# A change to a kernel

A Trainium2 kernel in raw Bass. Each change is traced through the code before it is run; then its result is given, and at the end why.

## The inputs

From the reference program:

~~~python
D_MODEL = 2048
BATCH = 1
SEQ = 256
DEPTH = 1
DEC_BATCH = 8
DEC_SEQ = 8
PAST_LEN = 1024
PAGE_SIZE = 128
N_HEADS = 16
HEAD_DIM = 64
KV_HEADS = 4
NSA_WIDTH = N_HEADS * HEAD_DIM
KV_WIDTH = KV_HEADS * HEAD_DIM
ROT_DIM = HEAD_DIM // 4
ROPE_THETA = 500000.0
L_CMP = 32
STRIDE = 16
CMP_R = L_CMP // STRIDE
CMP_HIDDEN = 128
L_SEL = 64
SEL_RATIO = L_SEL // STRIDE
SEL_INNER = (L_SEL - L_CMP) // STRIDE + 1
TOP_N = 16
WINDOW = 512
WIN_QB = 128
SEL_QB = 32
SGU_WIDTH = D_MODEL // 2
SGU_GROUPS = 8
SGU_GROUP_DIM = SGU_WIDTH // SGU_GROUPS
CHUNK = 128
MIX_WIDTH = NSA_WIDTH + SGU_WIDTH
IN_COLS = NSA_WIDTH + 6 * KV_WIDTH + 3 * N_HEADS + 2 * SGU_WIDTH
N_MEM = 256
MEM_HEADS = 4
MEM_HEAD_DIM = 128
MEM_WIDTH = MEM_HEADS * MEM_HEAD_DIM
N_GROUPS = 4
EXPERTS_PER_GROUP = 4
N_EXPERTS = N_GROUPS * EXPERTS_PER_GROUP
TOP_K_IN_GROUP = 2
EXPERT_FF = 512
EPS = 1e-6
NEG_INF = -1e30
BIG = 1e9
kernel_name = 'nsa_gmlp_hybrid_step'
~~~

The reference program's inputs, by name, type and shape:

~~~text
x_prompt: float32 [1, 256, 2048]
x_sample: float32 [8, 8, 2048]
cache_cmp_k: float32 [1, 80, 128, 4, 64]
cache_cmp_v: float32 [1, 80, 128, 4, 64]
cache_sel_k: float32 [1, 80, 128, 4, 64]
cache_sel_v: float32 [1, 80, 128, 4, 64]
cache_win_k: float32 [1, 8, 512, 4, 64]
cache_win_v: float32 [1, 8, 512, 4, 64]
cache_mem_k: float32 [1, 8, 256, 4, 128]
cache_mem_v: float32 [1, 8, 256, 4, 128]
page_table: int32 [8, 8]
mem_prompt: float32 [1, 256, 2048]
w_in: float32 [1, 2048, 4656]
g_attn_norm: float32 [1, 2048]
pe_cmp_k: float32 [1, 32, 64]
w_cmp_k1: float32 [1, 2048, 128]
w_cmp_k2: float32 [1, 128, 64]
pe_cmp_v: float32 [1, 32, 64]
w_cmp_v1: float32 [1, 2048, 128]
w_cmp_v2: float32 [1, 128, 64]
g_sgu_v: float32 [1, 1024]
w_sgu: float32 [1, 8, 128, 128]
b_sgu: float32 [1, 8, 128]
g_nsa_out: float32 [1, 1024]
g_sgu_out: float32 [1, 1024]
w_out: float32 [1, 2048, 2048]
g_mem_norm: float32 [1, 2048]
g_mem_src: float32 [1, 2048]
w_mem_q: float32 [1, 2048, 512]
w_mem_k: float32 [1, 2048, 512]
w_mem_v: float32 [1, 2048, 512]
w_mem_o: float32 [1, 512, 2048]
g_moe_norm: float32 [1, 2048]
w_router_group: float32 [1, 2048, 4]
w_router_expert: float32 [1, 2048, 16]
w_exp_gate: float32 [1, 16, 2048, 512]
w_exp_up: float32 [1, 16, 2048, 512]
w_exp_down: float32 [1, 16, 512, 2048]
g_final: float32 [2048]
~~~

## The kernel

This version passes the check below. Parts that the changes do not touch are left out, as marked.

~~~python
from contextlib import ExitStack, contextmanager
import concourse.bass as bass
import numpy as np
from concourse import mybir
F32 = mybir.dt.float32
I32 = mybir.dt.int32
ALU = mybir.AluOpType
ACT = mybir.ActivationFunctionType
AX = mybir.AxisListType.X
D = 2048
P = 128
KC = D // P
SEQ = 256
NB = 8
NT = 8
NS = NB * NT
# ... lines 17 to 20 left out
HD = 64
NG = 4
NJ = NH // NG
KVW = NG * HD
ROT = 16
STRIDE = 16
# ... lines 27 to 30 left out
NCP = NSUBP - 1
STRIDE_ROWS = PAGE // STRIDE
LSEL = 64
NBLK = PAST // LSEL
WIN = 512
SW = 1024
SG = 8
IN_COLS = 4656
IN_WIDE = 524
NMEM = 256
# ... lines 41 to 43 left out
NE = 16
FF = 512
# ... lines 46 to 48 left out
SCALE = HD ** -0.5
MSCALE = MD ** -0.5
Q_COLS = 1024
Z_COLS = IN_COLS - Q_COLS
# ... lines 53 to 59 stand in the diff
    rows = np.zeros((TILES, P))
    rows[0], rows[1] = p, P + p
    rows[2] = PAST + p % NT
# ... lines 63 to 70 left out
    parts = {
# ... lines 72 to 79 left out
        "block_id": np.tile(np.arange(NBLK), (P, 1)),
# ... lines 81 to 85 left out
        "rep": np.where(p[:, None] == bt[None, :] % NT, 1.0, 0.0),
        "same_b": np.where((p[:, None, None] // NT == np.arange(NB)[None, :, None])
                           & (p[:, None, None] % NT <= np.arange(NT)[None, None, :]), 1.0, 0.0),
# ... lines 89 to 101 stand in the diff
    at, off = {}, 0
    for k, v in parts.items():
# ... lines 104 to 109 left out
        self.sem, self.n, self.turn, self.eng = sem, 0, 0, None
# ... lines 111 to 113 left out
    def link(self, ins):
        self.n += 1
        ins.then_inc(self.sem, 1)
        self.eng.wait_ge(self.sem, self.turn + self.n)
    @contextmanager
    def loop(self, i, turns, per):
        start, self.turn = self.n, i * per
        yield
        assert self.n - start == per, self.n - start
        self.n, self.turn = start + turns * per, 0
def trunk(nc, A, out, scratch, const_at):
    top = ExitStack()
    with top:
        def sb(scope, name, shape, dt=F32):
            return scope.enter_context(nc.sbuf_tensor(name, shape, dt))
        kept_sems, phase_sems = [], []
        def sem(name, keep=False):
            handle = nc.alloc_semaphore(name=name)
            (kept_sems if keep else phase_sems).append(handle)
            return handle
# ... lines 134 to 137 left out
        bank2 = [top.enter_context(nc.psum_tensor(f"bank2_{i}", [P, 1024], F32)) for i in range(4)]
        bank = [bank2[i // 2][:, 512 * (i % 2):512 * (i % 2) + 512] for i in range(8)]
# ... lines 140 to 142 left out
        const = sb(top, "const", [P, n_const])
        def cst(name, **dims):
            a, n = const_at[name]
            v = const[:, a:a + n]
            return v.rearrange(dims.pop("to"), **dims) if dims else v
        ident = cst("ident")
# ... lines 149 to 152 left out
        gain_moe = sb(top, "gain_moe", [P, KC])
# ... lines 154 to 177 left out
        hT = in_scope.enter_context(nc.sbuf_tensor("hT", [P, KC, TOK], F32, side="right"))
        wbuf = [raw[:, :, :].rearrange("p u (c n) -> p (u c) n", n=512),
                in_scope.enter_context(nc.sbuf_tensor("w_in1", [P, KC * IN_WIDE], F32, side="right"))]
# ... lines 181 to 188 left out
        with ExitStack() as scope:
            mem_x = sb(scope, "mem_x", [P, 2, D])
            x0 = sb(scope, "x0", [P, TILES, D])
            hn = sb(scope, "hn", [P, 3, D])
# ... lines 193 to 199 left out
            first_loaded, gain_loaded, wv_loaded, const_loaded, pages_in, pages_cast, pages_spread = (sem(x) for x in (
# ... lines 201 to 203 left out
            NORMS = [(mem_x[:, r, :], P, mem_loaded[r], gain_src, hmT[:, :, r * P:(r + 1) * P], hn[:, r, :]) for r in range(2)] \
# ... lines 205 to 207 left out
            with nc.Block() as block:
                @block.sync
                def _(sp):
# ... lines 211 to 213 left out
                    sp.dma_start(mem_x[:, 1, :], A["mem_prompt"][0, P:2 * P]).then_inc(mem_loaded[1], 16)
                    for q in range(4):
                        sp.dma_start(wbuf[0][:, 4 * q:4 * q + 4, :], w_view("w_mem_k")[:, 4 * q:4 * q + 4, :]).then_inc(wk_loaded[q], 16)
                    for r in range(2):
                        sp.dma_start(x0[:, r, :], A["x_prompt"][0, r * P:(r + 1) * P, :]).then_inc(x_loaded[r], 16)
                    sp.dma_start(x0[0:NS, 2, :], A["x_sample"].rearrange("b t n -> (b t) n")).then_inc(x_loaded[2], 16)
                    sp.dma_start(gain_attn[:, :], A["g_attn_norm"][0].rearrange("(p c) -> p c", c=KC)).then_inc(gain_loaded, 16)
# ... lines 221 to 227 stand in the diff
                    sp.wait_ge(mem_made, 2)
                    for v in range(2):
                        load_in(sp, v, 0, 512)
                    sp.wait_ge(const_loaded, 16 * 5)
# ... lines 232 to 244 left out
                def _(dve):
                    own = dve_steps.on(dve)
                    def normalise(k):
                        src, rows, _, _, _, to = NORMS[k]
# ... lines 249 to 829 left out
                    def activate(turn):
                        heads, nk = heads_of(turn)
                        act.wait_ge(hid_added, turn + 1)
                        act.activation(hid[:, 0:heads * nk], hid[:, 0:heads * nk], ACT.Silu,
                                       bias=pe_bias[:, turn % 2:turn % 2 + 1]).then_inc(hid_ready, 1)
# ... lines 835 to 861 left out
                    def add(turn):
                        dve.wait_ge(hid_summed, turn + 1)
                        if turn:
                            dve.wait_ge(kv_made, turn)
                        if turn >= NB:
                            dve.tensor_copy(hid[:, 0:NG * NCP], bank[4 + turn % 2][:, 0:NG * NCP]).then_inc(hid_added, 1)
                            return
                        even, odd, _ = hid_banks(turn)
                        shared = shared_kept[:, :].rearrange("p (k m) -> p k m", m=HALF)
                        dve.wait_ge(hid_shared, turn + 1)
                        to = hid[:, 0:8 * NCS].rearrange("p (k n) -> p k n", n=NCS)
                        dve.tensor_tensor(to[:, :, 0:NCS:2], even.rearrange("p (k m) -> p k m", m=HALF), shared, ALU.add)
                        dve.tensor_tensor(to[:, :, 1:NCS:2], shared[:, :, 0:ODD], odd.rearrange("p (k m) -> p k m", m=ODD),
                                          ALU.subtract).then_inc(hid_added, 1)
# ... lines 876 to 1080 left out
                    def step(b, u, i, left):
                        for n, blocks in enumerate(PBLOCKS):
                            act.wait_ge(p_turned, b * 4 + n + 1)
                            full = [k for k, x in enumerate(blocks) if x[2] == P]
                            part = [k for k, x in enumerate(blocks) if x[2] < P]
                            for k in part:
                                act.copy(pT[0:NS, blocks[k][0], :], bank[6 + n % 2][0:NS, k * P:k * P + P])
                            a, z, slot = full[0], full[-1] + 1, blocks[full[0]][0]
                            act.copy(pT[:, slot:slot + z - a, :], bank[6 + n % 2][:, a * P:z * P].rearrange("p (k r) -> p k r", r=P)).then_inc(p_copied, 1)
                        if left > 1:
                            copy_keys(act, act.copy, 0, b + 2, range(4))
                        if left:
                            exps(b + 1, 1 - u)
                        if left > 1:
                            copy_keys(act, act.copy, 0, b + 2, range(4, 6))
                        if left:
                            act.wait_ge(o_made[u], i + 1)
                            values(b + 1)
# ... lines 1099 to 1162 left out
                    def step(b, u, i, left):
                        if left:
                            take(b + 1, 1 - u)
                            if left > 1:
                                queries(b + 2)
                                copy_keys(dve, dve.tensor_copy, 1, b + 2)
                            normalise(b + 1, 1 - u)
                        dve.wait_ge(o_made[u], i + 1)
                        for g in range(NG):
                            rows = slice(32 * g, 32 * g + 32)
                            ins = dve.tensor_copy(o_s[rows, b, :],
                                                  bank[3][rows, 256 + HD * (g % 2):256 + HD * (g % 2) + HD])
                        ins.then_inc(o_kept, 1)
                        if left:
                            compressed(b + 1)
# ... lines 1178 to 1501 left out
        experts = sb(top, "experts", [1, TURNS_MAX + 2], I32)
        ahead = sb(top, "ahead", [1, TURNS_MAX + 2], I32)
        rows_at = sb(top, "rows_at", [P, TURNS_MAX + 2], I32)
        token_of = sb(top, "token_of", [P, TURNS_MAX + 2])
        row_w = sb(top, "row_w", [P, TURNS_MAX + 2])
        w_r = const[:, P:P + KC * 32].rearrange("p (c n) -> p c n", n=32)
        ring_at = -(-nc.sbuf_base // 32) * 32
        W = sb(top, "W", [P, 3, KC * 512])
        ring = nc.alloc_sbuf_tensor_at("ring", [P, 5, KC * 512], F32, offset=ring_at)
        mixT_scope = top.enter_context(ExitStack())
# ... lines 1512 to 1534 stand in the diff
            ms_mix = sb(scope, "ms_mix", [P, TILES, 2])
# ... lines 1536 to 1555 left out
            ROWS = [P, P, NS]
            PARTS = [MH, MH, 2]
            SCORES = [bank2[2][:, :], bank2[3][:, :], bank[3]]
# ... lines 1559 to 1563 left out
            squared, scaled, rooted, normed, turned, drained, made, added = (sem("late_" + n) for n in (
                "squared", "scaled", "rooted", "normed", "turned", "drained", "made", "added"))
# ... lines 1566 to 1570 left out
            GAINS = [gain_mix, gain_mem, gain_moe]
# ... lines 1572 to 1578 stand in the diff
                @block.sync
                def _(sp):
# ... lines 1581 to 1583 left out
                    sp.dma_start(x[:, 0:2, :], A["x_prompt"][0].rearrange("(r p) n -> p r n", p=P)).then_inc(x_again, 16)
                    sp.dma_start(x[0:NS, 2, :], A["x_sample"].rearrange("b t n -> (b t) n")).then_inc(x_again, 16)
# ... lines 1586 to 1595 stand in the diff
                    sp.wait_ge(made, 9)
# ... lines 1597 to 1601 left out
                    for n in range(4):
                        sp.dma_start(w_o[:, :, 512 * n:512 * n + 512],
                                     A["w_mem_o"][0].rearrange("(c p) n -> p c n", p=P)[:, :, 512 * n:512 * n + 512]).then_inc(wo_loaded[n], 16)
                    sp.wait_ge(o_made, 3)
                    for e in range(2):
                        for q, load in enumerate(gate_loads(e)):
                            if e:
# ... lines 1609 to 1619 stand in the diff
                def _(pool):
# ... lines 1621 to 1623 left out
                def _(pe):
# ... lines 1625 to 1761 left out
                    def logits(r):
                        pe.wait_ge(drained, 24 + 4 * r + 4)
                        for c in range(KC):
# ... lines 1765 to 1771 stand in the diff
                    logits(1)
                    logits(2)
                @block.scalar
                def _(act):
# ... lines 1776 to 1801 left out
                    def exps(n):
                        act.wait_ge(max_ready, n + 1)
                        src = SCORES[n].rearrange("p (j k) -> p j k", k=NMEM)
# ... lines 1805 to 1843 left out
                def _(dve):
# ... lines 1845 to 1852 left out
                    def add(to, r, n):
                        cols = x[0:ROWS[r], r, 512 * n:512 * n + 512]
                        if r < 2:
                            dve.tensor_tensor(cols, to, cols, ALU.add).then_inc(added, 1)
                            return
                        dve.tensor_tensor(cols[:, 0:256], to[0:NS, 0:256], cols[:, 0:256], ALU.add)
                        dve.tensor_tensor(cols[:, 256:512], to[64:128, 0:256], cols[:, 256:512], ALU.add).then_inc(added, 1)
# ... lines 1860 to 1934 left out
                    for h in range(MH):
                        ins = dve.tensor_copy(o_mT[:, h, SEQ + 32:SEQ + 64].rearrange("p (b t) -> p b t", b=4),
# ... lines 1937 to 1951 left out
        with ExitStack() as scope:
            side = lambda scope, name, shape: scope.enter_context(nc.sbuf_tensor(name, shape, F32, side="right"))
            part = side(scope, "part", [P, TILES * P])
            PAIRS = 2 * TILES
# ... lines 1956 to 1958 left out
            oh = side(scope, "oh", [P, 3, TILES, 4])
            fl = side(scope, "fl", [P, 2, TILES, 4])
            m = side(scope, "m_", [P, 8, TILES])
# ... lines 1962 to 1968 stand in the diff
            total = side(scope, "total", [1, 2])
            owner = side(scope, "owner", [1, TURNS_MAX + 2, NE])
# ... lines 1971 to 1977 stand in the diff
            blank = side(scope, "blank", [P, TURNS_MAX + 2])
            token_at = side(scope, "token_at", [P, TURNS_MAX + 2])
            parts_kept = sem("r_parts_kept")
            logits_made, g_centred, g_exp, e_centred, e_exp, sel_ready, totals_made, rank_made, planes_ready, table_made = (
                sem("r_" + n) for n in ("logits_made", "g_centred", "g_exp", "e_centred", "e_exp", "sel_ready", "totals_made", "rank_made",
                                        "planes_ready", "table_made"))
            with nc.Block() as block:
# ... lines 1985 to 2019 left out
                def _(dve):
                    own = dve_steps.on(dve)
                    L = own.link
# ... lines 2023 to 2047 left out
                    for k in range(2):
                        ins = dve.tensor_tensor(sel[:, :, k, :].rearrange("p r (g j) -> p r g j", g=4),
# ... lines 2050 to 2053 left out
                    dve.tensor_tensor(both[:, :, :], both[:, :, :], wide(cst("valid"), NE), ALU.mult).then_inc(sel_ready, 1)
# ... lines 2055 to 2057 left out
                    L(dve.tensor_scalar(m[:, 6, :], m[:, 5, :], 1.0, None, ALU.add))
                    L(dve.tensor_tensor(m[:, 6, :], m[:, 6, :], m[:, 1, :], ALU.mult))
                    L(dve.reciprocal(wts[:, :, 0], m[:, 6, :]))
# ... lines 2061 to 2068 stand in the diff
                    L(dve.reduce_sum(start_at[:, :], prior[:, :, :], AX))
                    dve.wait_ge(rank_made, 1)
                    for r in range(TILES):
                        ins = dve.tensor_tensor(pick[:, 0, 2 * r:2 * r + 2, :], bank[1][:, NE * r:NE * r + NE].unsqueeze(1).to_broadcast([P, 2, NE]),
# ... lines 2073 to 2077 left out
                    dve.reduce_sum(rank[:, 0:2, :], pick[:, :, :, :], AX)
                    dve.reduce_sum(owner_f[:, :], owner[:, :, :], AX)
# ... lines 2080 to 2102 stand in the diff
                    L(dve.tensor_copy(row_w[:, :], table[:, 1, :]))
# ... lines 2104 to 2122 stand in the diff
            ms = side("f_ms", [P, TILES])
# ... lines 2124 to 2141 stand in the diff
                            sp.wait_ge(gu_used[q], turn)
                            sp.dma_start(dst, src, cond=(e > previous)).then_inc(u_loaded[q], 16)
                    def load_down(turn, e, previous):
                        for q, (dst, src) in enumerate(down_loads(e)):
                            sp.wait_ge(d_used[q], turn)
                            sp.dma_start(dst, src, cond=(e > previous)).then_inc(d_loaded[q], 16)
# ... lines 2148 to 2164 stand in the diff
                        dst = out["y_p"][0, r * P:(r + 1) * P] if r < 2 else out["y_s"].rearrange("b t n -> (b t) n")
                        sp.dma_start(dst, x[0:(P if r < 2 else NS), r, :]).then_inc(stored, 16)
                    sp.wait_ge(stored, 16 * TILES)
# ... lines 2168 to 2181 stand in the diff
                        gather(turn + 1)
                @block.tensor
# ... lines 2184 to 2271 stand in the diff
                            act.wait_ge(squared, k)
# ... lines 2273 to 2277 left out
                def _(dve):
# ... lines 2279 to 2337 stand in the diff
                        dve.wait_ge(squared, k + 1)
                        dve.tensor_scalar(ms[rows, r:r + 1], ms[rows, r:r + 1], 1.0 / D, EPS, ALU.mult, ALU.add).then_inc(scaled, 1)
# ... lines 2340 to 2356 left out
_SCRATCH = {"gates": (NS, 48), "hn": (SEQ + NS, D), "slots": ((3 * NE + 1) * P, 4), "moe_y": (2 * TILES * P, D)}
def kernel(**inputs):
# ... lines 2359 to 2363 left out
    const, const_at = shape_constants()
    arrays, args = {}, {}
    for name, value in list(inputs.items()) + [("const", const)]:
# ... lines 2367 to 2370 left out
    scratch = {n: nc.dram_tensor(f"scratch_{n}", shape, F32, kind="Internal").ap() for n, shape in _SCRATCH.items()}
# ... lines 2372 to 2374 left out
~~~

## The check

Each version is built for the chip and then run in the instruction-level simulator with its race detector on. The run must end, and the outputs must be finite and agree with the reference within bounds. A version can fail by a data race, a semaphore race, a deadlock, NaN or inf, wrong values, a read of memory that it has not written, or a refusal by the build. The simulator fills memory that was never written with NaN and refuses most reads of bytes that still belong to an earlier tile. The race detector takes semaphore waits and drains, with what follows from them, as order. Queue order serves between TensorE's matmuls and transposes, except in the row-tile case below; on another engine it does not order a compute instruction's write after an earlier compute instruction's read, whatever the distance. It also counts as data races, when nothing orders them, two engines on one PSUM bank and 32-partition quadrant, reads included; two matmuls from different row tiles of one tiling mode into one bank and quadrant; and two Pool instructions in which different Q7 cores both read or both write the same 16 partitions, the cores being counted from each operand's start partition. A wait on an engine's compute instruction covers its earlier compute instructions. Most reads of SBUF or PSUM bytes last written under another tensor's name are refused, padding included.

## Change 1, to the kernel above

~~~diff
--- before.py
+++ after.py
@@ -53,7 +53,9 @@
 C_KC, C_VC, C_KS, C_VS, C_KW, C_VW, C_G, C_U, C_V = 0, 256, 512, 768, 1024, 1280, 1536, 1584, 2608
 TILES = 3
 TOK = SEQ + NS
-TURNS_MAX = NE + 2 * (SEQ + NS) // NS
+UNIT = 32
+UNITS_EACH = TOK // UNIT
+TURNS_MAX = NE + 2 * TOK // UNIT
 BLANK = 1 << 20
 def shape_constants():
     p = np.arange(P)
@@ -89,13 +91,13 @@
         "valid": np.stack([np.ones(P), np.ones(P), (p < NS) * 1.0], 1),
         "token": np.stack([p, P + p, 2 * P + p], 1),
         "first": np.tile(4.0 - np.arange(4), (P, 1)),
-        "tile_over": np.tile(np.array([-1.0, NS, 2 * NS, 3 * NS, 4 * NS]), (P, 1)),
+        "tile_over": np.tile(np.array([-1.0] + [k * UNIT for k in range(1, UNITS_EACH)]), (P, 1)),
         "before": np.tile((np.arange(NE)[None, :] < np.arange(NE)[:, None]).reshape(1, -1) * 1.0, (P, 1)),
         "turn_no": np.tile(np.arange(TURNS_MAX + 2) * 1.0, (P, 1)),
-        "slot_no": np.tile(np.arange(P) % NS * 1.0, (P, 1)),
-        "half_row1": np.stack([2 * (r * P + p) + 1 for r in range(TILES) for k in range(2)], 1),
+        "slot_no": np.tile(np.arange(P) % UNIT * 1.0, (P, 1)),
+        "quarter_row1": np.stack([4 * (r * P + p) + 1 for r in range(TILES) for k in range(2)], 1),
         "lane_sum": np.where(p[:, None] % 32 == np.arange(20)[None, :], 1.0, 0.0),
-        "lane": (p // NS - 1)[:, None],
+        "lane": (p // UNIT - 1)[:, None],
         "page_of": np.where(p[:, None] == p[None, :] // STRIDE_ROWS, 1.0, 0.0),
         "row_of": (p % STRIDE_ROWS)[:, None],
     }
@@ -221,7 +223,7 @@
                     sp.dma_start(wbuf[1][:, :, :], w_view("w_mem_v")).then_inc(wv_loaded, 16)
                     sp.dma_start(const[:, GAP_END:], A["const"][:, GAP_END:]).then_inc(const_loaded, 16)
                     sp.dma_start(gain_mem[:, :], A["g_mem_norm"][0].rearrange("(p c) -> p c", c=KC)).then_inc(const_loaded, 16)
-                    sp.dma_start(gain_moe[:, :].rearrange("p (h c) -> p h c", h=2), A["g_moe_norm"][0].rearrange("(h p c) -> p h c", h=2, p=P)).then_inc(const_loaded, 16)
+                    sp.dma_start(gain_moe[:, :].rearrange("p (h c) -> p h c", h=4), A["g_moe_norm"][0].rearrange("(h p c) -> p h c", h=4, p=P)).then_inc(const_loaded, 16)
                     sp.dma_start(gain_mix[0:64, :], A["g_nsa_out"][0].rearrange("(p c) -> p c", c=KC)).then_inc(const_loaded, 16)
                     sp.dma_start(gain_mix[64:128, :], A["g_sgu_out"][0].rearrange("(p c) -> p c", c=KC)).then_inc(const_loaded, 16)
                     sp.dma_start(pages_T[:, :], A["page_table"].rearrange("(i u) n -> (u n) i", u=2), allow_slow_non_contiguous=True).then_inc(pages_in, 16)
@@ -1512,23 +1514,24 @@
         mixT = sb(mixT_scope, "mixT", [P, KC, TOK])
         wide_of = lambda k: W[:, k, :].rearrange("p (c n) -> p c n", n=512)
         wr_loaded, wr_padded, parts_made = (sem("r_" + n) for n in ("wr_loaded", "wr_padded", "parts_made"))
-        g_loaded, u_loaded, d_loaded, gu_used, d_used = ([sem(f"e_{n}{q}") for q in range(4)]
-                                                         for n in ("g_loaded", "u_loaded", "d_loaded", "gu_used", "d_used"))
+        g_loaded, g_copied, u_loaded, d_loaded, gu_used, d_used = ([sem(f"e_{n}{q}") for q in range(4)]
+                                                         for n in ("g_loaded", "g_copied", "u_loaded", "d_loaded", "gu_used", "d_used"))
         w_u = ring[:, 3, :].rearrange("p (c n) -> p c n", n=FF)
+        w_g = ring[:, 4, :].rearrange("p (c n) -> p c n", n=FF)
         w_d = W[:, 1, :].rearrange("p (c n) -> p c n", n=D)
-        def gate_unit(e):
-            return (e * 2 + 2) % 3 * 2
+        def gate_slot(e):
+            return e % 2 * 2
         quarter = lambda q: slice(4 * q, 4 * q + 4)
         def gate_loads(e):
-            g = A["w_exp_gate"][0, bass.ds(e, 1)].rearrange("o (h p c) f -> (o p) h c f", h=2, p=P)
-            w_g = ring[:, bass.ds(gate_unit(e), 1), :].rearrange("p o (c n) -> p (o c) n", n=FF)
-            return [(w_g[:, quarter(q), :], g[:, q // 2, quarter(q % 2), :]) for q in range(4)]
+            g = A["w_exp_gate"][0, bass.ds(e, 1)].rearrange("o (h p c) f -> (o p) h c f", h=4, p=P)
+            held = ring[:, bass.ds(gate_slot(e), 1), :].rearrange("p o (c n) -> p (o c) n", n=FF)
+            return [(held[:, quarter(q), :], g[:, q]) for q in range(4)]
         def up_loads(e):
-            up = A["w_exp_up"][0, bass.ds(e, 1)].rearrange("o (h p c) f -> (o p) h c f", h=2, p=P)
-            return [(w_u[:, quarter(q), :], up[:, q // 2, quarter(q % 2), :]) for q in range(4)]
+            up = A["w_exp_up"][0, bass.ds(e, 1)].rearrange("o (h p c) f -> (o p) h c f", h=4, p=P)
+            return [(w_u[:, quarter(q), :], up[:, q]) for q in range(4)]
         def down_loads(e):
-            d = A["w_exp_down"][0, bass.ds(e, 1)].rearrange("o (p c) n -> (o p) c n", c=4)
-            return [(w_d[:, q, :], d[:, q, :]) for q in range(4)]
+            d = A["w_exp_down"][0, bass.ds(e, 1)].rearrange("o (h p c) n -> (o p) h c n", h=2, p=P)
+            return [(w_d[:, q, :], d[:, q // 2, q % 2, :]) for q in range(4)]
         with ExitStack() as scope:
             hqT = sb(scope, "hqT", [P, MH, TOK])
             o_mT = sb(scope, "o_mT", [P, MH, TOK])
@@ -1572,7 +1575,7 @@
             hn_of = lambda kind, r: (hn_moe if kind == MOE else mix)[0:ROWS[r], r, :]
             def chunk_of(kind, r, c):
                 if kind == MOE:
-                    return hn_of(kind, r)[:, 1024 * (c // 8) + c % 8:1024 * (c // 8) + 1024:8]
+                    return hn_of(kind, r)[:, 512 * (c // 4) + c % 4:512 * (c // 4) + 512:4]
                 return hn_of(kind, r)[:, c:D:KC]
             T_BANKS = [(3, 7), (3, 7), (0, 1)]
             with nc.Block() as block:
@@ -1586,10 +1589,10 @@
                     sp.dma_start(w_blocks[1], w_out[:, :, 512:1024]).then_inc(block_loaded[0], 16)
                     for b in range(NB):
                         sp.dma_start(m_k[:, b], tiled("cache_mem_k", b)).then_inc(mk_loaded, 16)
-                    for h in range(2):
+                    for h in range(4):
                         for name, a, z in (("w_router_group", 0, 4), ("w_router_expert", 4, 20)):
-                            sp.dma_start(w_r[:, 8 * h:8 * h + 8, a:z],
-                                         A[name][0, 1024 * h:1024 * h + 1024].rearrange("(p c) n -> p c n", p=P)).then_inc(wr_loaded, 16)
+                            sp.dma_start(w_r[:, 4 * h:4 * h + 4, a:z],
+                                         A[name][0, 512 * h:512 * h + 512].rearrange("(p c) n -> p c n", p=P)).then_inc(wr_loaded, 16)
                     for n in range(2, 4):
                         sp.wait_ge(made, 3 * (n - 1))
                         sp.dma_start(w_blocks[n], w_out[:, :, 512 * n:512 * n + 512]).then_inc(block_loaded[n - 1], 16)
@@ -1609,11 +1612,6 @@
                                 sp.wait_ge(g_loaded[q], 16)
                             sp.dma_start(*load).then_inc(g_loaded[q], 16)
                     for r in range(TILES):
-                        if r == 2:
-                            sp.wait_ge(made, 24)
-                            for q, load in enumerate(gate_loads(2)):
-                                sp.wait_ge(g_loaded[q], 32)
-                                sp.dma_start(*load).then_inc(g_loaded[q], 16)
                         sp.wait_ge(normed, 2 * TILES + r)
                         sp.dma_start(scratch["hn"][r * P:r * P + ROWS[r]], hn_of(MOE, r)).then_inc(hn_stored, 16)
                 @block.gpsimd
@@ -1765,7 +1763,7 @@
                             lane = slice(32 * (c % 4), 32 * (c % 4) + 32)
                             mm = pe.matmul(bank[3][lane, r * P:r * P + ROWS[r]], w_r[:, c, :], mixT[:, c, r * P:r * P + ROWS[r]], start=(c < 4), stop=(c >= KC - 4))
                         mm.then_inc(parts_made, 1)
-                    pe.wait_ge(wr_loaded, 64)
+                    pe.wait_ge(wr_loaded, 128)
                     pe.wait_ge(wr_padded, 1)
                     logits(0)
                     turn(MOE, 2)
@@ -1962,7 +1960,7 @@
             sel = side(scope, "sel", [P, TILES, 2, NE])
             both = side(scope, "both", [P, TILES, NE])
             wts = side(scope, "wts", [P, TILES, 2])
-            over = side(scope, "over", [P, NE, 5])
+            over = side(scope, "over", [P, NE, UNITS_EACH])
             tiles = side(scope, "tiles", [P, NE])
             prior = side(scope, "prior", [P, NE, NE])
             start_at = side(scope, "start_at", [P, NE])
@@ -1971,7 +1969,7 @@
             owner_f = side(scope, "owner_f", [1, TURNS_MAX + 2])
             pick = side(scope, "pick", [P, 2, PAIRS, NE])
             rank = side(scope, "rank", [P, 3, PAIRS])
-            past = side(scope, "past", [P, PAIRS, 4])
+            past = side(scope, "past", [P, PAIRS, UNITS_EACH - 1])
             turn_hot = side(scope, "turn_hot", [P, PAIRS, TURNS_MAX + 2])
             slot_hot = const[:, 640:640 + PAIRS * P].rearrange("p (j r) -> p j r", r=P)
             planes = side(scope, "planes", [P, PAIRS, 2, TURNS_MAX + 2])
@@ -2061,8 +2059,8 @@
                     L(dve.tensor_tensor(wts[:, :, 1], wts[:, :, 0], m[:, 5, :], ALU.mult))
                     dve.wait_ge(totals_made, 1)
                     selj = sel[:, :, :, :].rearrange("p r k e -> p (r k) e")
-                    L(dve.tensor_tensor(over[:, :, :], bank[0][:, 0:NE].unsqueeze(2).to_broadcast([P, NE, 5]),
-                                        cst("tile_over").unsqueeze(1).to_broadcast([P, NE, 5]), ALU.is_gt))
+                    L(dve.tensor_tensor(over[:, :, :], bank[0][:, 0:NE].unsqueeze(2).to_broadcast([P, NE, UNITS_EACH]),
+                                        cst("tile_over").unsqueeze(1).to_broadcast([P, NE, UNITS_EACH]), ALU.is_gt))
                     L(dve.reduce_sum(tiles[:, :], over[:, :, :], AX))
                     L(dve.tensor_tensor(prior[:, :, :], cst("before", to="p (e f) -> p e f", e=NE),
                                         tiles[:, :].unsqueeze(1).to_broadcast([P, NE, NE]), ALU.mult))
@@ -2080,23 +2078,23 @@
                     dve.tensor_copy(turn_count[:, 0:1], total[:, 0:1])
                     L(dve.tensor_scalar(turn_count[:, 1:2], total[:, 0:1], -1.0, None, ALU.add))
                     dve.tensor_scalar(experts[:, :], owner_f[:, :], -1.0, None, ALU.add)
-                    dve.tensor_scalar(ahead[:, :], owner_f[:, :], 1.0, float(NE - 1), ALU.add, ALU.min)
-                    L(dve.tensor_tensor(past[:, :, :], rank[:, 0, :].unsqueeze(2).to_broadcast([P, PAIRS, 4]),
-                                        cst("tile_over")[:, 1:5].unsqueeze(1).to_broadcast([P, PAIRS, 4]), ALU.is_ge))
+                    dve.tensor_scalar(ahead[:, :], owner_f[:, :], float(NE - 1), None, ALU.min)
+                    L(dve.tensor_tensor(past[:, :, :], rank[:, 0, :].unsqueeze(2).to_broadcast([P, PAIRS, UNITS_EACH - 1]),
+                                        cst("tile_over")[:, 1:].unsqueeze(1).to_broadcast([P, PAIRS, UNITS_EACH - 1]), ALU.is_ge))
                     L(dve.reduce_sum(rank[:, 2, :], past[:, :, :], AX))
                     L(dve.tensor_tensor(rank[:, 1, :], rank[:, 1, :], rank[:, 2, :], ALU.add))
-                    dve.scalar_tensor_tensor(out=rank[:, 0, :], in0=rank[:, 2, :], scalar=-float(NS), in1=rank[:, 0, :], op0=ALU.mult, op1=ALU.add)
+                    dve.scalar_tensor_tensor(out=rank[:, 0, :], in0=rank[:, 2, :], scalar=-float(UNIT), in1=rank[:, 0, :], op0=ALU.mult, op1=ALU.add)
                     L(dve.tensor_tensor(turn_hot[:, :, :], rank[:, 1, :].unsqueeze(2).to_broadcast([P, PAIRS, TURNS_MAX + 2]),
                                         cst("turn_no").unsqueeze(1).to_broadcast([P, PAIRS, TURNS_MAX + 2]), ALU.is_equal))
                     dve.tensor_tensor(slot_hot[:, :, :], rank[:, 0, :].unsqueeze(2).to_broadcast([P, PAIRS, P]),
                                       cst("slot_no").unsqueeze(1).to_broadcast([P, PAIRS, P]), ALU.is_equal)
-                    for v, value in enumerate((cst("half_row1"), wts[:, :, :].rearrange("p r k -> p (r k)"))):
+                    for v, value in enumerate((cst("quarter_row1"), wts[:, :, :].rearrange("p r k -> p (r k)"))):
                         ins = dve.tensor_tensor(planes[:, :, v, :], turn_hot[:, :, :], value.unsqueeze(2).to_broadcast([P, PAIRS, TURNS_MAX + 2]), ALU.mult)
                     ins.then_inc(planes_ready, 1)
                     dve.wait_ge(table_made, 1)
                     table = bank[2][:, 0:2 * (TURNS_MAX + 2)].rearrange("p (v t) -> p v t", v=2)
                     dve.tensor_scalar(token_at[:, :], table[:, 0, :], cst("lane"), 0.0, ALU.add, ALU.max)
-                    dve.tensor_scalar(token_of[:, :], table[:, 0, :], 0.5, -0.5, ALU.mult, ALU.add)
+                    dve.tensor_scalar(token_of[:, :], table[:, 0, :], 0.25, -0.25, ALU.mult, ALU.add)
                     L(dve.tensor_scalar(blank[:, :], table[:, 0, :], 0.5, float(BLANK), ALU.is_lt, ALU.mult))
                     dve.tensor_copy(rows_at[:, 0:1], token_at[:, 0:1])
                     dve.tensor_tensor(rows_at[:, 1:], token_at[:, 1:], blank[:, 1:], ALU.add)
@@ -2104,19 +2102,19 @@
         mixT_scope.close()
         with ExitStack() as scope:
             side = lambda name, shape, dt=F32: scope.enter_context(nc.sbuf_tensor(name, shape, dt, side="right"))
-            hT = side("hT_e", [P, KC, NS])
-            gate = side("gate", [P, FF])
+            hT = side("hT_e", [P, 4, 4, UNIT])
+            gate = side("gate", [P, FF // 2])
             from_row = side("from_row", [P, 1], I32)
-            token_no = side("token_no", [P, 5, NS])
+            token_no = side("token_no", [P, UNITS_EACH, UNIT])
             own_rows = side("own_rows", [P, TOK])
-            UP = slice(NS, P)
-            LANES = [slice(0, NS), UP]
-            y = const[:, P:P + 1024].rearrange("p (h n) -> p h n", h=2)
-            rows_in = const[:, P + 1024:P + 2048]
-            actT = const[:, P + 2048:P + 2048 + 4 * NS].rearrange("p (k r) -> p k r", k=4)
-            pe_passed, slot_ready, h_turned, h_copied, silu_ready, act_ready, a_turned, a_copied, y_copied_a, y_copied_d = (
+            UP = slice(P // 2, P)
+            LANES = [slice(UNIT * n, UNIT * n + UNIT) for n in range(4)]
+            y = const[:, P:P + 512]
+            rows_in = const[:, P + 512:P + 1024]
+            actT = const[:, P + 1024:P + 1024 + 4 * UNIT].rearrange("p (c h r) -> p c h r", c=2, h=2)
+            pe_passed, slot_ready, h_turned, h_copied, silu_ready, act_ready, a_turned, a_copied, y_copied = (
                 sem("e_" + n) for n in ("pe_passed", "slot_ready", "h_turned", "h_copied", "silu_ready", "act_ready", "a_turned", "a_copied",
-                                        "y_copied_a", "y_copied_d"))
+                                        "y_copied"))
             gathered = sem("e_gathered")
             own_ready, moved, added, own_moved, summed = (sem("e_" + n) for n in ("own_ready", "moved", "added", "own_moved", "summed"))
             junk = w_d[:, 0, :]
@@ -2124,18 +2122,18 @@
             squared, scaled, rooted, ready, stored = (sem("f_" + n) for n in ("squared", "scaled", "rooted", "ready", "stored"))
             ORDER = [0, 1, 2]
             gf_loaded = sem("f_gf_loaded")
-            gf = ring[:, gate_unit(NE - 3), 0:D]
-            GATE, ACT_T, ROWS_B = bank[4], bank[5], (bank[6], bank[7])
-            MOVES = [(0, 0, 1), (0, 1, 0), (1, 0, 1), (1, 1, 0), (2, None, 1)]
-            LAST_BANKS = {0: (1, 0), 1: (2, 3), 2: (1, 1)}
-            MOVE_AFTER = {2: 0, 6: 1, 10: 2, 13: 3, 15: 4}
+            gf = ring[:, gate_slot(NE - 2), 0:D]
+            GATE, DOWN, ROWS_B, ACT_T = bank[4], bank[5], bank[6], bank[7]
+            TILE_ROWS = [P, P, NS]
+            MOVE_AFTER = {3: 0, 10: 1, 15: 2}
+            LAST_BANKS = [bank[0:4], bank[4:8], bank[0:4]]
             def count(eng, k):
                 return eng.value_load(turn_count[0:1, k:k + 1], min_val=NE - k, max_val=TURNS_MAX - k)
             with nc.Block() as block:
                 @block.sync
                 def _(sp):
                     expert_of = lambda turn: sp.value_load(experts[0:1, bass.ds(turn, 1)], min_val=0, max_val=NE - 1)
-                    ahead_of = lambda turn: sp.value_load(ahead[0:1, bass.ds(turn, 1)], min_val=2, max_val=NE - 1)
+                    ahead_of = lambda turn: sp.value_load(ahead[0:1, bass.ds(turn, 1)], min_val=1, max_val=NE - 1)
                     n = count(sp, 0)
                     def load_up(turn, e, previous):
                         for q, (dst, src) in enumerate(up_loads(e)):
@@ -2148,17 +2146,18 @@
                     def load_gate_ahead(turn):
                         following, before = ahead_of(turn), ahead_of(turn - 1)
                         for q, (dst, src) in enumerate(gate_loads(following)):
-                            sp.wait_ge(g_loaded[q], turn * 16 + 32)
+                            sp.wait_ge(g_loaded[q], turn * 16 + 16)
+                            sp.wait_ge(g_copied[q], turn)
                             sp.dma_start(dst, src, cond=(following > before)).then_inc(g_loaded[q], 16)
                     with sp.Fori(1, n) as turn:
                         e, previous = expert_of(turn), expert_of(turn - 1)
                         load_up(turn, e, previous)
+                        load_down(turn, e, previous)
                         load_gate_ahead(turn)
-                        load_down(turn, e, previous)
                     last = count(sp, 1)
                     for q in range(4):
                         sp.wait_ge(gu_used[q], last)
-                        sp.wait_ge(g_loaded[q], last * 16 + 48)
+                        sp.wait_ge(g_loaded[q], last * 16 + 32)
                     sp.dma_start(gf, A["g_final"].partition_broadcast(P)).then_inc(gf_loaded, 16)
                     for k, r in enumerate(ORDER):
                         sp.wait_ge(ready, k + 1)
@@ -2168,14 +2167,14 @@
                     sp.wait_ge(window_out, 32 * NB)
                 @block.gpsimd
                 def _(pool):
-                    half_rows = scratch["hn"].rearrange("r (h c) -> (r h) c", h=2)
+                    quarter_rows = scratch["hn"].rearrange("r (h c) -> (r h) c", h=4)
                     def gather(turn):
                         pool.tensor_copy(from_row[:, :], rows_at[:, bass.ds(turn, 1)]).then_inc(slot_ready, 1)
                         pool.wait_ge(slot_ready, turn + 1)
                         pool.sem_inc(pool_passed, 1)
-                        pool.indirect_dma_start(out=rows_in, out_offset=None, in_=half_rows,
+                        pool.indirect_dma_start(out=rows_in, out_offset=None, in_=quarter_rows,
                                                 in_offset=bass.IndirectOffsetOnAxis(ap=from_row[:, 0:1], axis=0),
-                                                bounds_check=2 * (SEQ + NS) - 1, oob_is_err=False).then_inc(gathered, 16)
+                                                bounds_check=4 * TOK - 1, oob_is_err=False).then_inc(gathered, 16)
                     gather(0)
                     with pool.Fori(0, count(pool, 1)) as turn:
                         pool.wait_ge(h_turned, turn + 1)
@@ -2184,88 +2183,93 @@
                 def _(pe):
                     def turn_rows(turn):
                         pe.wait_ge(gathered, turn * 16 + 16)
+                        for k in range(4):
+                            mm = pe.transpose(ROWS_B[:, k * P:k * P + P], rows_in[:, k:512:4], ident)
+                        mm.then_inc(h_turned, 1)
+                    def move(turn, r):
+                        if r == 0:
+                            pe.wait_ge(own_ready, turn + 1)
+                            pe.wait_ge(y_copied, turn + 1)
+                        pe.wait_ge(added, turn * 3 + r + 3)
                         pe.sem_inc(pe_passed, 1)
-                        for k in range(8):
-                            for h, lane in enumerate(LANES):
-                                mm = pe.transpose(ROWS_B[h][:, k * NS:k * NS + NS], rows_in[lane, k:1024:8], ident[lane, lane])
-                        mm.then_inc(h_turned, 1)
-                    def move(turn, k):
-                        r, half, to = MOVES[k]
-                        if k == 0:
-                            pe.wait_ge(own_ready, turn + 1)
-                            pe.wait_ge(y_copied_a, turn + 1)
-                            pe.wait_ge(y_copied_d, turn + 1)
-                        pe.wait_ge(added, turn * 5 + k + 4)
-                        pe.sem_inc(pe_passed, 1)
-                        for n in range(4) if half is None else (2 * half, 2 * half + 1):
-                            lane = LANES[n % 2]
-                            rows = slice(0, P) if r < 2 else LANES[n // 2]
-                            mm = pe.matmul(bank2[to][rows, 512 * (n % 2):512 * (n % 2) + 512], own_rows[lane, P * r:min(P * r + P, TOK)],
-                                           y[lane, n // 2, :], start=True, stop=True)
+                        for n, lane in enumerate(LANES):
+                            mm = pe.matmul(bank[n][0:TILE_ROWS[r], :], own_rows[lane, P * r:P * r + TILE_ROWS[r]], y[lane, :], start=True, stop=True)
                         mm.then_inc(moved, 1)
-                    def gate_up(turn, e, moving=None):
-                        w_g = ring[:, bass.ds(gate_unit(e), 1), :].rearrange("p o (c n) -> p (o c) n", n=FF)
-                        pe.wait_ge(h_copied, turn * 2 + 2)
+                    def gate_up(turn, moving=None):
+                        pe.wait_ge(h_copied, turn + 1)
                         for q in range(4):
-                            pe.wait_ge(g_loaded[q], turn * 16 + 16)
+                            pe.wait_ge(g_copied[q], turn + 1)
                             pe.wait_ge(u_loaded[q], turn * 16 + 16)
                             pe.sem_inc(pe_passed, 1)
-                            for c in range(4 * q, 4 * q + 4):
-                                pe.matmul(GATE[0:NS, :], hT[:, c, :], w_g[:, c, :], start=(c == 0), stop=(c == KC - 1))
-                                mm = pe.matmul(GATE[UP, :], hT[:, c, :], w_u[:, c, :], start=(c == 0), stop=(c == KC - 1))
-                                if c == 4 * q + 3:
+                            for k in range(4):
+                                c = 4 * q + k
+                                for n, lane in enumerate(LANES):
+                                    cols = slice(256 * (n % 2), 256 * (n % 2) + 256)
+                                    mm = pe.matmul(GATE[lane, 0:256], hT[:, k, q, :], (w_g if n < 2 else w_u)[:, c, cols], start=(c == 0), stop=(c == KC - 1))
+                                if k == 3:
                                     mm.then_inc(gu_used[q], 1)
                                 if moving is not None and c in MOVE_AFTER:
                                     move(moving, MOVE_AFTER[c])
                     def down(turn):
                         pe.wait_ge(act_ready, turn + 1)
                         pe.sem_inc(pe_passed, 1)
-                        for k in range(4):
-                            mm = pe.transpose(ACT_T[:, k * NS:k * NS + NS], gate[UP, k:FF:4], ident[UP, UP])
+                        for c in range(2):
+                            mm = pe.transpose(ACT_T[:, c * 2 * UNIT:(c + 1) * 2 * UNIT], gate[UP, c:256:2], ident[UP, UP])
                         mm.then_inc(a_turned, 1)
                         pe.wait_ge(a_copied, turn + 1)
-                        pe.wait_ge(added, turn * 5 + 4)
                         for q in range(4):
                             pe.wait_ge(d_loaded[q], turn * 16 + 16)
-                            for n in range(4):
-                                mm = pe.matmul(bank[n // 2][LANES[n % 2], :], actT[:, q, :], w_d[:, q, 512 * n:512 * n + 512], start=(q == 0), stop=(q == 3))
+                            for n, lane in enumerate(LANES):
+                                mm = pe.matmul(DOWN[lane, :], actT[:, q % 2, q // 2, :], w_d[:, q, 512 * n:512 * n + 512], start=(q == 0), stop=(q == 3))
                             mm.then_inc(d_used[q], 1)
-                    expert_of = lambda turn: pe.value_load(experts[0:1, bass.ds(turn, 1)], min_val=0, max_val=NE - 1)
                     last = count(pe, 1)
                     turn_rows(0)
-                    gate_up(0, expert_of(0))
+                    gate_up(0)
                     with pe.Fori(0, last) as turn:
                         turn_rows(turn + 1)
-                        e = expert_of(turn + 1)
                         down(turn)
-                        gate_up(turn + 1, e, turn)
+                        gate_up(turn + 1, turn)
                     down(last)
                     pe.wait_ge(own_ready, last + 1)
-                    pe.wait_ge(y_copied_a, last + 1)
-                    pe.wait_ge(y_copied_d, last + 1)
-                    pe.wait_ge(added, last * 5 + 5)
+                    pe.wait_ge(y_copied, last + 1)
+                    pe.wait_ge(added, last * 3 + 3)
                     pe.sem_inc(pe_passed, 1)
                     for k, r in enumerate(ORDER):
                         if k == 2:
                             pe.wait_ge(summed, 1)
-                        for n in range(4):
-                            lane = LANES[n % 2]
-                            rows = slice(0, P) if r < 2 else LANES[n // 2]
-                            to = LAST_BANKS[r][n // 2]
-                            mm = pe.matmul(bank2[to][rows, 512 * (n % 2):512 * (n % 2) + 512], own_rows[lane, P * r:min(P * r + P, TOK)],
-                                           y[lane, n // 2, :], start=True, stop=True)
+                        for n, lane in enumerate(LANES):
+                            mm = pe.matmul(LAST_BANKS[k][n][0:TILE_ROWS[r], :], own_rows[lane, P * r:P * r + TILE_ROWS[r]], y[lane, :], start=True, stop=True)
                         mm.then_inc(own_moved, 1)
                 @block.scalar
                 def _(act):
-                    def step(turn):
+                    def copy_gate(turn, q):
+                        held = ring[:, bass.ds(gate_slot(expert_of(turn)), 1), :].rearrange("p o (c n) -> p (o c) n", n=FF)
+                        act.wait_ge(g_loaded[q], turn * 16 + 16)
+                        act.copy(w_g[:, quarter(q), :], held[:, quarter(q), :]).then_inc(g_copied[q], 1)
+                    def activate(turn):
                         act.wait_ge(gu_used[3], turn + 1)
-                        act.activation(gate[UP, :], GATE[0:NS, :], ACT.Silu).then_inc(silu_ready, 1)
+                        act.activation(gate[UP, :], GATE[0:P // 2, 0:256], ACT.Silu).then_inc(silu_ready, 1)
+                    def keep_act(turn):
                         act.wait_ge(a_turned, turn + 1)
-                        act.copy(actT, ACT_T[:, 0:4 * NS].rearrange("p (k r) -> p k r", k=4)).then_inc(a_copied, 1)
+                        act.copy(actT, ACT_T[:, 0:4 * UNIT].rearrange("p (c h r) -> p c h r", c=2, h=2)).then_inc(a_copied, 1)
+                    def keep_y(turn):
                         act.wait_ge(d_used[3], turn + 1)
-                        act.copy(y[:, 0, :], bank[0]).then_inc(y_copied_a, 1)
-                    with act.Fori(0, count(act, 0)) as turn:
-                        step(turn)
+                        act.copy(y, DOWN).then_inc(y_copied, 1)
+                    expert_of = lambda turn: act.value_load(experts[0:1, bass.ds(turn, 1)], min_val=0, max_val=NE - 1)
+                    for q in range(4):
+                        copy_gate(0, q)
+                    last = count(act, 1)
+                    with act.Fori(0, last) as turn:
+                        activate(turn)
+                        copy_gate(turn + 1, 0)
+                        keep_act(turn)
+                        copy_gate(turn + 1, 1)
+                        copy_gate(turn + 1, 2)
+                        keep_y(turn)
+                        copy_gate(turn + 1, 3)
+                    activate(last)
+                    keep_act(last)
+                    keep_y(last)
                     for k, r in enumerate(ORDER):
                         act.wait_ge(summed, k + 1)
                         if k:
@@ -2279,59 +2283,49 @@
                     own = dve_steps.on(dve)
                     def drain(turn):
                         dve.wait_ge(h_turned, turn + 1)
-                        for h in range(2):
-                            dve.tensor_tensor(hT[:, 8 * h:8 * h + 8, :], ROWS_B[h].rearrange("p (c r) -> p c r", c=8),
-                                              gain_moe[:, 8 * h:8 * h + 8].unsqueeze(2).to_broadcast([P, 8, NS]), ALU.mult).then_inc(h_copied, 1)
+                        dve.tensor_tensor(hT[:, :, :, :], ROWS_B.rearrange("p (k h r) -> p k h r", k=4, h=4),
+                                          gain_moe[:, :].rearrange("p (h k) -> p k h", h=4).unsqueeze(3).to_broadcast([P, 4, 4, UNIT]), ALU.mult).then_inc(h_copied, 1)
                     def activate(turn):
                         dve.wait_ge(silu_ready, turn + 1)
-                        dve.scalar_tensor_tensor(out=gate[UP, :], in0=GATE[UP, :],
+                        dve.scalar_tensor_tensor(out=gate[UP, :], in0=GATE[UP, 0:256],
                                                  scalar=row_w[UP, bass.ds(turn, 1)], in1=gate[UP, :],
                                                  op0=ALU.mult, op1=ALU.mult).then_inc(act_ready, 1)
                     def find_rows(turn):
                         dve.tensor_scalar(own_rows[:, :], token_no[:, :, :].rearrange("p k j -> p (k j)"), token_of[:, bass.ds(turn, 1)], None,
                                           ALU.is_equal).then_inc(own_ready, 1)
-                    def keep_y(turn):
-                        dve.wait_ge(d_used[3], turn + 1)
-                        dve.tensor_copy(y[:, 1, :], bank[1]).then_inc(y_copied_d, 1)
-                    def add_parts(r, parts):
-                        rows = P if r < 2 else NS
-                        for half, src in parts:
-                            cols = slice(1024 * half, 1024 * half + 1024)
-                            ins = dve.tensor_tensor(x[0:rows, r, cols], x[0:rows, r, cols], src, ALU.add)
+                    def add_tile(r, banks):
+                        rows = slice(0, TILE_ROWS[r])
+                        for h, src in enumerate(banks):
+                            cols = slice(1024 * h, 1024 * h + 1024)
+                            ins = dve.tensor_tensor(x[rows, r, cols], x[rows, r, cols], src[rows, :], ALU.add)
                         return ins
-                    def add(turn, k):
-                        r, half, to = MOVES[k]
-                        dve.wait_ge(moved, turn * 5 + k + 1)
-                        parts = [(half, bank2[to][:, :])] if r < 2 else [(h, bank2[to][LANES[h], :]) for h in range(2)]
-                        add_parts(r, parts).then_inc(added, 1)
-                    dve.tensor_copy(token_no[:, 0, :], cst("slot_no")[:, 0:NS])
-                    own.link(dve.tensor_tensor(token_no[:, 1:5, :], cst("slot_no")[:, 0:NS].unsqueeze(1).to_broadcast([P, 4, NS]),
-                                               cst("tile_over")[:, 1:5].unsqueeze(2).to_broadcast([P, 4, NS]), ALU.add))
-                    dve.sem_inc(added, 5)
+                    def add(turn, r):
+                        dve.wait_ge(moved, turn * 3 + r + 1)
+                        add_tile(r, bank2[0:2]).then_inc(added, 1)
+                    dve.tensor_copy(token_no[:, 0, :], cst("slot_no")[:, 0:UNIT])
+                    own.link(dve.tensor_tensor(token_no[:, 1:, :], cst("slot_no")[:, 0:UNIT].unsqueeze(1).to_broadcast([P, UNITS_EACH - 1, UNIT]),
+                                               cst("tile_over")[:, 1:].unsqueeze(2).to_broadcast([P, UNITS_EACH - 1, UNIT]), ALU.add))
+                    dve.sem_inc(added, 3)
                     drain(0)
                     activate(0)
                     find_rows(0)
                     drain(1)
-                    keep_y(0)
-                    for k in range(4):
-                        add(0, k)
+                    add(0, 0)
+                    add(0, 1)
                     last = count(dve, 1)
                     with dve.Fori(1, last) as turn:
                         activate(turn)
-                        add(turn - 1, 4)
+                        add(turn - 1, 2)
                         find_rows(turn)
                         drain(turn + 1)
-                        keep_y(turn)
-                        for k in range(4):
-                            add(turn, k)
+                        add(turn, 0)
+                        add(turn, 1)
                     activate(last)
-                    add(last - 1, 4)
+                    add(last - 1, 2)
                     find_rows(last)
-                    keep_y(last)
-                    def add_last(r):
-                        rows = P if r < 2 else NS
-                        dve.wait_ge(own_moved, ORDER.index(r) + 1)
-                        add_parts(r, [(h, bank2[LAST_BANKS[r][h]][:, :] if r < 2 else bank2[LAST_BANKS[r][h]][LANES[h], :]) for h in range(2)]).then_inc(summed, 1)
+                    def add_last(k):
+                        dve.wait_ge(own_moved, k + 1)
+                        add_tile(ORDER[k], bank2[2:4] if k == 1 else bank2[0:2]).then_inc(summed, 1)
                     def finish(k):
                         r = ORDER[k]
                         rows = slice(0, P if r < 2 else NS)
~~~

### Trace

1. Hunks in order.
 - Constants: UNIT=32, UNITS_EACH=320/32=10, TURNS_MAX=16+640/32=36 (was 26). `tile_over` has 10 columns, `turn_no` 38, `slot_no` is p%32, `quarter_row1` replaces `half_row1`, `lane` is p//32-1.
 - `gain_moe`, `w_r`, `chunk_of` go from halves to quarters of D; `wr_loaded` wait 64→128.
 - Ring: gates move from slots 4,2,0 to slots 0,2. `w_g` is slot 4, `w_u` slot 3, `w_d` slot 1. New semaphores `g_copied[q]`.
 - Late phase: the `gate_loads(2)` block and its waits are removed.
 - Routing: shapes widened; `ahead` becomes owner_f capped at 15.
 - Expert phase: `hT`, `gate`, `y`, `rows_in`, `actT`, banks 4–7, moves in banks 0–3, and all five engine programs are rewritten.

2. Routing values. `over` compares with -1,32,…,288, so an empty expert keeps one unit and 320 tokens take 10. `past` uses the last 9 thresholds, matching `UNITS_EACH - 1`. The plane carries 4·token+1, and adding p//32-1 gives 4·token+lane. The largest is 4·319+3=1279, equal to `bounds_check=4 * TOK - 1`. `token_of` is 0.25·v-0.25=token, and a blank gives -0.25, which matches no entry of `token_no`. Turn 0 has no blank added, so `rows_in` is wholly written first. The table needs 2·38=76 columns of bank 2.

3. Layout of the contraction. The transpose of `rows_in[:, k:512:4]` puts hn[r, 512h+4j+k] at row j, column 32h+r. `drain` reads it as (k h r), and the gain view `p (h k) -> p k h` selects gain[512h+4p+k]. The weights use `(h p c)` with chunk c=4q+k, and `gate_up` uses `hT[:, k, q, :]`. These agree. Router chunk 4h+c and `chunk_of` agree too; eight router loads make 128. The gain operand has three free dims, as the existing `p r (g j)` tensor_tensor does.

4. Down projection. GATE rows 0–63 hold two gate halves, and rows 64–127 two up halves. Row 64+32h+r of `gate` is act[r,256h+col]. `gate[UP, c:256:2]` gives `actT[j,c,h,r]` for index 256h+2j+c. `down_loads` reads h=q//2, c=q%2, the same index. Is DOWN lane n the right output? Lane n holds columns 512n, and the move sends it to bank n, column block n of x. It closes there.

5. PSUM. In a move, row tile 32n writes bank n only, so no two row tiles share a bank. `gate_up` and DOWN use four column tiles in separate quadrants; the Trainium skill's PSUM page states that one `first_mm` clears bank × written quadrants, so the four groups are independent. ACT_T (bank 7) is rewritten after `a_copied`; DOWN (bank 5) after `y_copied`, awaited at r==0 of the move; GATE after `act_ready`; ROWS_B after `h_copied`. The last k=1 uses banks 4–7 after `y_copied, last + 1`.

6. `added` and `moved`. The seed is 3. For turn 0: move r=0 needs 3, r=1 needs 4, r=2 needs 5. DVE does add(0,0) and add(0,1), then add(0,2) in iteration 1 after activate(1). PE reaches move r=2 at c=15, after `gu_used[3]`, so activate(1) can run. For turn t the waits are 3t+3, 3t+4, 3t+5. At the end 3+3·last equals the PE wait. No cycle.

7. Gates in the loop. The late phase leaves `g_loaded` at 32. sp turn 1 waits 32 and `g_copied` 1, then adds to 48; act's copy for turn 2 waits 48. With expert(t)=e new, gate e+1 overwrites slot of e-1, whose last copy is turn t-1, covered by `g_copied[q], turn`. `w_g` quarters are rewritten after `gu_used[3], turn + 1`, which covers all earlier matmuls of the turn. Could act starve PE? copy_gate(t+1,0) needs sp's load at turn t, which needs `d_used` ≥ t, `gu_used` ≥ t, `g_copied` ≥ t and `g_loaded` ≥ 16t+16: all from earlier turns.

8. End. The final `g_loaded` is 32+16·last, as awaited. `gf` takes slot 0 (expert 14). `gu_used` ≥ last implies copies through turn last-1, and the last turn is expert 15 in slot 2. `y`, `own_rows` and `actT` rewrites follow `d_used[3]` or `moved`. Space: the final phase's right side shrinks; routing's growth is about 2 KiB, and its total cannot be formed.

9. The removed block. Waits that went: `sp.wait_ge(made, 24)` and `sp.wait_ge(g_loaded[q], 32)`. The old mapping put e=0 in slot (2%3)·2=4, e=1 in slot 2, e=2 in slot 0. Thus behind `sp.wait_ge(o_made, 3)` alone only slots 4 and 2 were written. Slot 0 was written only behind `made` ≥ 24. Now `gate_loads(0)` writes slot 0 straight after `o_made` 3. Who still reads slot 0 then?

10. `ring_at` is the base just before `W`, so ring slots 0–2 cover W's planes. `w_out` blocks make 4·3=12 of `made`; the memory output projection with `w_o` has four column blocks by three tiles, which fits the other 12. `w_o` is 4·2048=8192 floats, one slot. Its matmuls run after `o_made` 3, since they consume `o_mT`. It cannot sit in slots 2 or 4, which the passing kernel overwrote at `o_made` 3. mixT holds slot 3 until the logits. That leaves slot 0 or 1, and the slot-0 load was the one made to wait for the last projection matmul. The line naming `w_o`'s plane is left out, so the tenant is inferred, not seen.

11. Does another printed wait delay the slot 0 write? For e=0 the `if e:` guard skips the `g_loaded` wait, and nothing else stands between `o_made` and the DMA. If `w_o` is in slot 0, the DMA overwrites weights while PE reads them, with no order on any schedule. The first access to meet it lies in the late phase, ahead of the expert loop.

12. Weighing. The expert loop, its counts, layouts and banks close line by line. The one open place is slot 0 losing its `made` ≥ 24 guard and being loaded at `o_made` 3. Should `w_o` lie in slot 1, the old wait was merely late and the version would pass. On the printed evidence the forecast leans to a data race between the gate 0 load and the reads of the memory output weights.

Verdict before the run: it fails with a data race (chance of passing: 45 in 100).

### Result

The version failed with a data race.

~~~text
RaceCondition: Single-core race (core 0)
WRITE(ring_6543) without proper synchronization with prior op READ(W) which is PE instruction #3211, but this WRITE is only synchronized with PE instructions through #3210. The current op is SDMA packets on HWDGE queue of SP (qSPDynamicHW) engines 0,1,2,3,4,5,6,7,8,9,10,11,12,13,14,15 (#295 on engine 0).
Prior Instruction I-7290 :  PE Matmult wait:S[late_added]>=13 out=[dt.float32@bank2_2_set:[[1024, 128], [1, 512]]] in=[dt.float32@W_set:[[24576, 128], [1, 512]], dt.float32@o_mT_set+128:[[1280, 128], [1, 128]]] start_tensor_calc=True stop_tensor_calc=False tile_size=(128, 128) tile_position=(0, 0) 
Current Instruction I-6591 :  SP DMACopy wait:S[m_o_made]>=3 out=[dt.float32@ring_6543_set:[[40960, 128], [1, 2048]]] in=[dt.float32@in_w_exp_gate_set:[[2048, 128], [1, 2048]]] queue=qSPDynamicHW mode=Copy oob_is_err=True cce_op=AluOpType.bypass single_packet=False ant_dge_precooked=True  update:S[e_g_loaded0]+=16
~~~

## Trying a fix

Steps 9 to 11 found it: I-6591 is `gate_loads(0)` writing ring slot 0 behind `o_made` 3, and PE #3211 reads W's plane 0 with `o_mT`, one instruction past #3210. The removed `made` 24 wait must return, now before the slot 0 write.

~~~diff
--- before.py
+++ after.py
@@ -1607,4 +1607,5 @@
                                      A["w_mem_o"][0].rearrange("(c p) n -> p c n", p=P)[:, :, 512 * n:512 * n + 512]).then_inc(wo_loaded[n], 16)
                     sp.wait_ge(o_made, 3)
+                    sp.wait_ge(made, 24)
                     for e in range(2):
                         for q, load in enumerate(gate_loads(e)):
~~~

The wait on `made` 24 covers all earlier TensorE reads of plane 0, so the slot 0 load follows them. The counts of `g_loaded` and the order of experts 0 and 1 stay. The `hn` stores now come after this wait; the projection likely needs none of them, so a deadlock is unlikely. The main risk is a fault in the rewritten expert loop, which the first error may have hidden. Chance of passing: 77 in 100.

The patched version passed the check.

The run confirms that the second wait ends the race, and the check found no later fault; the patched version was not run on a chip. The patch cures the fault. It also holds expert 1's load into slot 2 and the first two `hn` stores behind `made` 24, which they did not wait for before. Both loads could wait at `r == 2`, where `made` 24 stood. "must return" is too strong: any wait that follows the projection's last read of plane 0 would do, placed before the slot 0 load. That `made` 24 covers all those reads, and that the projection needs none of the `hn` stores, rests on left-out lines; the run, which ended without a race, bears both out.

## Why change 1 failed

The deciding rule, that a DMA's write must be ordered after another engine's earlier read of the same bytes, even under another tensor's name, comes from the message and the check. Before the change, experts 0 and 1 went to slots 4 and 2, and only the later load into slot 0 needed the `made` wait. A chip could read wrong weights here (not run): the Trainium skill's page "Trainium Architecture — The Big Picture" says that the engines synchronise only through semaphores, and by the message the write's wait does not cover this read.

The trace in hindsight. The forecast was right, with the right pair. Step 9 decided it: it listed the waits lost with the removed block and recomputed the old slots as 4, 2, 0. Step 10 placed `w_o` by elimination because its line is left out; it called the tenant "inferred, not seen". The message settles that doubt: a matmul on `o_mT` reads `W` at its start, so the weights do lie in slot 0 and the slot 1 alternative in step 12 is dead. Step 10 is too broad in "Its matmuls run after `o_made` 3, since they consume `o_mT`": a matmul needs only its own part of `o_mT`, as #3211 reads only tokens 128 to 255 of one head. Its wait for `late_added` 13 suggests that a projection matmul for another tile came earlier, among the instructions through #3210 that the write already follows; the lines that would show it are left out. The expert-loop closures of steps 5 to 8 fit the patched version too, which keeps those lines and the slots unchanged and passes.

To carry over. When a change renumbers buffer slots or removes a guarded load, list which slot each load wrote behind which wait, and check that the slot's new first writer is still ordered after its old readers, aliases under another tensor's name included.
